# A change to a kernel

A Trainium2 kernel in Tile. Each change is traced through the code before it is run; then its result is given, and at the end why.

## The inputs

From the reference program:

~~~python
D_MODEL = 2048
BATCH = 1
SEQ = 256
DEPTH = 2
MIX_WIDTH = 2048
CONV_WIDTH = 1024
CONV_KERNEL = 31
MOBA_HEADS = 8
MOBA_HEAD_DIM = 128
MOBA_WIDTH = MOBA_HEADS * MOBA_HEAD_DIM
MOBA_BLOCK = 256
MOBA_TOPK = 3
MOBA_QCHUNK = 32
EVEN_IN = 3 * CONV_WIDTH + 4 * MOBA_WIDTH
DSA_HEADS = 16
DSA_HEAD_DIM = 128
DSA_WIDTH = DSA_HEADS * DSA_HEAD_DIM
Q_LORA = 512
KV_LORA = 256
IDX_HEADS = 16
IDX_DIM = 64
DSA_TOPK_MAX = 256
DSA_QCHUNK = 128
ODD_IN = Q_LORA + KV_LORA + IDX_DIM + IDX_HEADS + DSA_WIDTH
N_EVEN = (DEPTH + 1) // 2
N_ODD = DEPTH // 2
EPS = 1e-6
DEPTH_2 = 1
N_DN_HEADS = 8
DN_HEAD_DIM = 128
DN_WIDTH = N_DN_HEADS * DN_HEAD_DIM
N_FOURIER_GROUPS = 8
FOURIER_GROUP_DIM = 128
FOURIER_WIDTH = N_FOURIER_GROUPS * FOURIER_GROUP_DIM
CONV_WIDTH_2 = 5
CHUNK = 64
D_FF = 4 * D_MODEL
N_BRANCHES = 2
SPLIT_SIZES = (DN_WIDTH, DN_WIDTH, DN_WIDTH, DN_WIDTH, FOURIER_WIDTH, 4 * N_DN_HEADS, N_BRANCHES * D_MODEL)
IN_WIDTH = int(sum(SPLIT_SIZES))
def setup_inputs(seed=0):
    out = dict(first_inputs(seed))
    for name, value in second_inputs(seed + 1).items():
        if name != "x":
            out[name + "_2"] = value
    return out
def setup_inputs(seed=0):
    import zlib
    import numpy as np
    out = dict(_drawn_inputs(seed))
    spreads = {}
    factors = {'even_norm': 7.755,
     'even_b_glu': 8.0,
     'even_b_dw': 6.25,
     'even_conv_ln_g': 8.0,
     'even_conv_ln_b': 8.0,
     'even_b_pw': 7.255,
     'odd_norm': 4.294,
     'odd_q_norm': 5.846,
     'odd_kv_norm': 8.0,
     'odd_ik_ln_g': 5.805,
     'odd_ik_ln_b': 6.809,
     'g_mix_2': 4.341,
     'g_dn_head_2': 22.498,
     'g_mlp_2': 12.021,
     'g_final_2': 8.425}
    for name, (base, spread) in spreads.items():
        noise = np.random.default_rng([zlib.crc32(name.encode()), seed]).standard_normal(out[name].shape)
        drawn = base * np.exp(spread * noise) if base else spread * noise
        out[name] = jnp.asarray(drawn.astype(out[name].dtype))
    for name, factor in factors.items():
        out[name] = (out[name] * factor).astype(out[name].dtype)
    return out
~~~

## The kernel

This version passes the check below. Parts that the changes do not touch are left out, as marked.

~~~python
import math
from functools import partial
from contextlib import ExitStack
import numpy as np
import concourse.bass as bass
import concourse.tile as tile
from concourse import mybir
from concourse._compat import with_exitstack
F32 = mybir.dt.float32
F32R = mybir.dt.float32r
BF16 = mybir.dt.bfloat16
AF = mybir.ActivationFunctionType
ALU = mybir.AluOpType
AX = mybir.AxisListType
PSUM = bass.MemoryType.PSUM
P = 128
T = 256
D = 2048
EPS = 1e-6
NEG = -1e30
GONE = -3e38
# ... lines 22 to 27 stand in the diff
    ("final_norm", 16), ("g_mix", 16), ("g_mlp", 16), ("g_head", 1), ("w_dw", 248), ("conv_w", 120),
]
COL_AT = {}
_n = 0
for _k, _w in COLS:
    COL_AT[_k] = (_n, _w)
    _n += _w
NCOLS = _n
@with_exitstack
def body(ctx: ExitStack, tc: tile.TileContext, I, out, stop=None, dbg=None):
    nc = tc.nc
    cst = ctx.enter_context(tc.tile_pool(name="cst", bufs=1))
    wp = ctx.enter_context(tc.tile_pool(name="wp", bufs=3))
    act = ctx.enter_context(tc.tile_pool(name="act", bufs=4))
    tmp = ctx.enter_context(tc.tile_pool(name="tmp", bufs=2))
    pan = ctx.enter_context(tc.tile_pool(name="pan", bufs=2, space=PSUM))
    pms = ctx.enter_context(tc.tile_pool(name="pms", bufs=4, space=PSUM))
    g0 = cst.tile([P, 16], F32, name="g0")
    with tc.high_priority():
        nc.sync.dma_start(g0, I["cols"][:, 0:16])
    cols = cst.tile([P, NCOLS], F32, name="cols")
    nc.gpsimd.dma_start(cols, I["cols"])
    kons = cst.tile([P, 128 + 384], F32, name="kons")
    nc.gpsimd.dma_start(kons, I["kons"])
    ident = kons[:, 0:128]
    cmask = kons[:, 128:512]
    ones = cst.tile([P, P], F32, name="ones")
    nc.vector.memset(ones, 1.0)
    eps = cst.tile([P, 1], F32, name="eps")
    nc.vector.memset(eps, EPS)
    def col(name, j, n=1):
        o, _ = COL_AT[name]
        return cols[:, o + j : o + j + n]
    blk = ExitStack()
    b1 = blk.enter_context(tc.tile_pool(name="b1", bufs=1))
    xres = b1.tile([P, 2, D], F32, name="xres")
    def ms(name, tag="ms"):
        return pms.tile([P, 512], F32, name=name, tag=tag, bufs=2)
    def mb(name):
        return ms(name, "mb")
    def ps_panel(name):
        return pan.tile([P, 2, 512], F32, name=name, tag="pan")
    aside, due = [], [0.0]
    def split_w(raw, nk, ncol, name):
        with tc.high_priority():
            hi = wp.tile([P, WK, 512], F32R, name=f"wh_{name}", tag="wh", bufs=WB)
            lo = wp.tile([P, WK, 512], F32R, name=f"wl_{name}", tag="wl", bufs=WB)
            h, l = hi[:, :nk, :ncol], lo[:, :nk, :ncol]
            nc.scalar.copy(h, raw)
# ... lines 77 to 89 left out
    def gemm(W, c0, ncol, kts, xs, mode, ps, before=None):
        n = len(kts)
        at = 0
        rk = 2 if before else RK
        for s in range(0, n, rk):
# ... lines 95 to 98 left out
            with tc.high_priority():
                raw = wp.tile([P, RK, 512], F32, name=f"wr_{uid[0]}", tag="wr", bufs=RB)
                nc.sync.dma_start(
                    raw[:, : len(grp), :ncol],
                    W[grp[0] * P : (grp[-1] + 1) * P, c0 : c0 + ncol].rearrange(
# ... lines 104 to 106 left out
            for u in range(0, len(grp), WK):
                sub = grp[u : u + WK]
                wh, wl = split_w(raw[:, u : u + len(sub), :ncol], len(sub), ncol, f"{uid[0]}_{u}")
                for k, kt in enumerate(sub):
                    xh, xl = xs(kt)
                    first, last = at == 0, at == n - 1
                    at += 1
# ... lines 114 to 120 left out
                    else:
                        for j in range((ncol + P - 1) // P):
                            m = min(P, ncol - j * P)
                            o = ps[:m, j // 2, (j % 2) * T : (j % 2 + 1) * T]
                            c = slice(j * P, j * P + m)
                            st = first and j % 2 == 0
                            nc.tensor.matmul(o, wh[:, k, c], xh, start=st, stop=False, skip_group_check=True)
                            nc.tensor.matmul(o, wh[:, k, c], xl, start=False, stop=False, skip_group_check=True)
                            nc.tensor.matmul(o, wl[:, k, c], xh, start=False, stop=last, skip_group_check=True)
    def panel_pair(name, dt=F32R, tag="x"):
        h = act.tile([P, 4, T], dt, name=f"{name}h", tag=f"{tag}h")
        l = act.tile([P, 4, T], dt, name=f"{name}l", tag=f"{tag}l")
        return h, l
    def lookup(pairs):
        return lambda kt: (pairs[kt // 4][0][:, kt % 4, :], pairs[kt // 4][1][:, kt % 4, :])
    def split(hi, lo, src):
        nc.scalar.copy(hi, src)
        nc.vector.tensor_sub(lo, src, hi.bitcast(F32))
    def rsqrt_of(o, ss, n, add=EPS):
        uid[0] += 1
        w = ss.shape[1]
        pool = here[0] if w > 2 else tmp
        a = pool.tile([P, w], F32, name=f"rs_{uid[0]}", tag=f"rs{w}", bufs=1 if w > 2 else 2)
        nc.vector.tensor_scalar(a, ss, 1.0 / n, add, op0=ALU.mult, op1=ALU.add)
        nc.scalar.activation(o, a, AF.Abs_reciprocal_sqrt)
        nc.vector.tensor_mul(a, a, o)
        nc.vector.scalar_tensor_tensor(a, a, -0.5, o, ALU.mult, ALU.mult)
        nc.vector.scalar_tensor_tensor(o, a, 1.5, o, ALU.add, ALU.mult)
    def row_bcast(r, name):
        rb = cst.tile([P, 512], F32, name=name, tag="rbc", bufs=2)
        ps = ms(f"{name}_ps")
        for tt in range(2):
            dg = tmp.tile([P, P], F32, name=f"{name}_dg{tt}", tag="dg")
# ... lines 154 to 180 left out
    def attend(name, qT, kT, v0, v1, bias, scale):
# ... lines 182 to 184 left out
        S = b1.tile([P, 384], F32, name=f"{name}_S", tag="att_s", bufs=2)
        nc.vector.tensor_add(S, s[:, 0:384], bias)
        m = b1.tile([P, 8], F32, name=f"{name}_m", tag="att_m", bufs=2)
        cut = (slice(0, 128), slice(128, 384))
        for tt in range(2):
            nc.vector.tensor_reduce(m[:, tt : tt + 1], S[:, cut[tt]], AX.X, ALU.max)
        nc.vector.tensor_scalar(m[:, 2:4], m[:, 0:2], -scale, None, op0=ALU.mult)
        for tt in range(2):
# ... lines 193 to 197 left out
        for tt in range(2):
# ... lines 199 to 208 left out
    def out_proj(W, kts, xs, name, gain, res, old=None):
# ... lines 210 to 212 left out
        for p in range(4):
# ... lines 214 to 216 left out
            for tt in range(2):
                nc.vector.tensor_add(res[:, tt, c], ps[:, tt, :], old(tt, p))
                sq = tmp.tile([P, 512], BF16, name=f"{name}_sq{p}{tt}", tag="sq")
                nc.scalar.activation(sq, res[:, tt, c], AF.Square, accum_out=ss[:, tt, p : p + 1])
            pr = panel_pair(f"{name}_x{p}")
# ... lines 222 to 237 left out
    e0 = start.enter_context(tc.tile_pool(name="ev0", bufs=1))
    xp = []
    acc = e0.tile([P, 4, T], F32, name="sumsq")
    def load_x(p):
        raw = e0.tile([P, 4, T], F32, name=f"xraw{p}", tag="xraw", bufs=4)
        pr = panel_pair(f"x0_{p}")
# ... lines 244 to 254 left out
        else:
            sq = e0.tile([P, 4, T], F32, name=f"xsq{p}", tag="xsq", bufs=2)
# ... lines 257 to 262 left out
    ps = ms("ev_ss")
# ... lines 264 to 269 left out
    ps = ms("ev_rt_ps")
    for tt in range(2):
        nc.tensor.transpose(ps[:, tt * P : (tt + 1) * P], rb[:, tt * P : (tt + 1) * P], ident)
    for tt in range(2):
        nc.scalar.copy(rt[:, tt : tt + 1], ps[:, tt * P : tt * P + 1])
    start.close()
    with tc.tile_pool(name="ev", bufs=2) as ev:
# ... lines 277 to 308 left out
        for lst, c0, nm in ((q, 3072, "q"), (k, 4096, "k")):
# ... lines 310 to 322 left out
        for tt in range(2):
# ... lines 324 to 345 left out
        for p in range(2):
            nc.vector.tensor_tensor(cacc[p], cacc[p], mu[:, None, :].to_broadcast([P, 4, T]), op=ALU.subtract)
            sq = u[p]
# ... lines 349 to 393 left out
    with tc.tile_pool(name="od", bufs=2) as od:
        W = I["odd_w_in"]
        ps = ps_panel("cq")
        gemm(W, 0, 512, K16, xs, "A", ps)
        st = od.tile([P, 24], F32, name="od_st", tag="st", bufs=1)
        def rms_scale(ps, c0, n, at):
            for tt in range(2):
                sq = tmp.tile([P, 512], BF16, name=f"lsq{at}{tt}", tag="sq")
# ... lines 402 to 410 left out
        for tt in range(2):
# ... lines 412 to 415 left out
        ps = ps_panel("ckv")
# ... lines 417 to 419 left out
        for tt in range(2):
# ... lines 421 to 424 left out
        for tt in range(2):
# ... lines 426 to 433 left out
        for tt in range(2):
            a = lat2[:, tt, 256:320]
            nc.vector.tensor_scalar(a, a, st[:, 10 + tt : 11 + tt], None, op0=ALU.subtract)
            nc.scalar.activation(lat2[:, tt, 320:384], a, AF.Square, accum_out=st[:, 12 + tt : 13 + tt])
        rsqrt_of(st[:, 14:16], st[:, 12:14], 64)
        for tt in range(2):
            a = lat2[:, tt, 256:320]
            nc.vector.tensor_scalar(lat2[:, tt, 320:384], a, st[:, 14 + tt : 15 + tt], None, op0=ALU.mult)
            nc.vector.tensor_scalar(a, a, st[:, 14 + tt : 15 + tt], None, op0=ALU.mult)
        transposed_pair(kvp, [lat2[:, 0, :], lat2[:, 1, :]], lambda kt: col("kv_norm", kt), 0, 2)
        ips = ms("ikT_ps")
        for tt in range(2):
            nc.tensor.transpose(ips[:, tt * P : (tt + 1) * P], lat2[:, tt, 256:384], ident)
        ikT = od.tile([P, T], F32, name="ikT", tag="ikT", bufs=1)
        nc.scalar.activation(ikT, ips[:, 0:T], AF.Identity, scale=col("ik_g", 0), bias=col("ik_b", 0))
# ... lines 449 to 451 left out
        for p in range(2):
            ps = ps_panel(f"iq{p}")
            gemm(I["odd_w_iq"], p * 512, 512, [0, 1, 2, 3], cqs, "B", ps)
            t = od.tile([P, 4, T], F32, name=f"iq_{p}", tag="oq")
            nc.scalar.copy(t.rearrange("p (a b) t -> p a (b t)", a=2), ps)
            iq.append(t)
        sc = od.tile([P, 384], F32, name="sc", tag="sc", bufs=1)
        for h in range(16):
            t = iq[h // 8][:, (h % 8) // 2, :]
            b = (h % 2) * 64
            ps = (ms if h % 2 else mb)(f"ix{h}")
# ... lines 463 to 467 left out
            for tt, c in ((0, slice(0, 128)), (1, slice(128, 384))):
                nc.vector.scalar_tensor_tensor(
                    sc[:, c], rl[:, c], iw[:, tt, h : h + 1], prev[:, c], ALU.mult, ALU.add
                )
        m8 = od.tile([P, 2, 8], F32, name="m8", tag="m8", bufs=1)
        for _ in range(8):
            for tt, c in ((0, slice(0, 128)), (1, slice(128, 384))):
                nc.vector.max(out=m8[:, tt, :], in_=sc[:, c])
                nc.vector.match_replace(out=sc[:, c], in_to_replace=m8[:, tt, :], in_values=sc[:, c], imm_value=GONE)
        nc.vector.tensor_scalar(sc, sc, GONE / 2, NEG, op0=ALU.is_gt, op1=ALU.mult)
        nc.vector.tensor_add(sc, sc, cmask)
        sg = []
        for p in range(4):
            ps = ps_panel(f"og{p}")
            gemm(W, 848 + p * 512, 512, K16, xs, "B", ps)
# ... lines 483 to 485 left out
            sg.append(t)
        yp = []
        for p in range(4):
            ps = ps_panel(f"oq{p}")
            gemm(I["odd_w_qb"], p * 512, 512, [0, 1, 2, 3], cqs, "B", ps)
            q = od.tile([P, 4, T], F32, name=f"oq_{p}", tag="oq")
            nc.scalar.copy(q.rearrange("p (a b) t -> p a (b t)", a=2), ps)
            ps = ps_panel(f"ok{p}")
            gemm(I["uk"], p * 512, 512, [0, 1], kvs, "B", ps)
            k = od.tile([P, 4, T], F32, name=f"ok_{p}", tag="ok")
            nc.scalar.copy(k.rearrange("p (a b) t -> p a (b t)", a=2), ps)
            ps = ps_panel(f"ov{p}")
            gemm(I["uv"], p * 512, 512, [0, 1], kvs, "A", ps)
            v = od.tile([P, 2, 512], F32, name=f"ov_{p}", tag="ov")
            nc.scalar.copy(v, ps)
            pr = panel_pair(f"y1_{p}", tag="y")
            for j in range(4):
# ... lines 503 to 507 left out
                split(pr[0][:, j, :], pr[1][:, j, :], sg[p][:, j, :])
            yp.append(pr)
    mid = blk.enter_context(tc.tile_pool(name="mid", bufs=1))
    fnb = mid.tile([P, D], F32, name="fnb")
    nc.gpsimd.dma_start(fnb, I["final_norm"].partition_broadcast(P))
    fgm = cst.tile([P, 16], F32, name="fgm")
    nc.vector.tensor_mul(fgm, col("final_norm", 0, 16), col("g_mix", 0, 16))
    xp, ss = out_proj(I["odd_w_out"], K16, lookup(yp), "oo", lambda kt: fgm[:, kt : kt + 1], xres)
# ... lines 516 to 518 left out
    dr = ctx.enter_context(tc.tile_pool(name="dr", bufs=1, space=bass.MemoryType.DRAM))
    x2d = dr.tile([P, 2, D], F32, name="x2d")
    rf = rstd_of(ss, "fin1")
    ss = cst.tile([P, 2, 4], F32, name="x2_ss", tag="ss", bufs=2)
    for p in range(4):
        c = slice(p * 512, (p + 1) * 512)
        for tt in range(2):
            nc.vector.scalar_tensor_tensor(xres[:, tt, c], xres[:, tt, c], rf[:, tt : tt + 1], fnb[:, c], ALU.mult, ALU.mult)
            sq = tmp.tile([P, 512], BF16, name=f"x2_sq{p}{tt}", tag="sq")
            nc.scalar.activation(sq, xres[:, tt, c], AF.Square, accum_out=ss[:, tt, p : p + 1])
        nc.gpsimd.dma_start(x2d[:, :, c], xres[:, :, c])
    r2 = rstd_of(ss, "mix")
    rt = cst.tile([P, 2], F32, name="b2_rt")
    nc.vector.tensor_mul(rt, rf, r2)
    rb = row_bcast(rt, "b2_rb")
    blk.close()
    xs = lookup(xp)
    gated = dr.tile([8, P, 4, T], F32, name="gated")
    zd = dr.tile([2, P, 4, T], F32, name="zd")
# ... lines 538 to 559 stand in the diff
            pre = b2.tile([P, 4, T], F32, name=f"{name}_pre", tag="pre", bufs=2)
            mul_rows(pre, ps, rb)
            return pre
        def convolved(c0, ft0, name):
# ... lines 564 to 570 stand in the diff
                for j in range(4):
                    nc.vector.scalar_tensor_tensor(
                        cv[:, j, a:b], pre[:, j, a + o : b + o], col("conv_w", (ft0 + j) * 5 + s), cv[:, j, a:b],
# ... lines 574 to 590 stand in the diff
            gemm(W, 5120, 32, K16, xs, "B", ps)
            sc = ef("scal_sb", (32, T))
            nc.vector.tensor_tensor(sc, ps[:32, 0, 0:T], rb[:32, 0:T], op=ALU.mult)
            tp = ms("scal_tp")
# ... lines 595 to 604 stand in the diff
            nc.scalar.activation(l, u, AF.Ln)
            nc.vector.tensor_scalar(c, u, -1.0, None, op0=ALU.add)
            nc.vector.tensor_tensor(c, e, c, op=ALU.subtract)
            nc.vector.reciprocal(m, u)
# ... lines 609 to 686 stand in the diff
            N3, S3, U3 = sq3(N), sq3(S), sq3(U)
            for c in range(B - 1, 0, -1):
                w = [64, c, B - c]
                nc.vector.tensor_tensor(
                    U3[:, 0:c, c:B], N3[:, 0:c, c : c + 1].to_broadcast(w), S3[:, c : c + 1, c:B].to_broadcast(w), op=ALU.mult
# ... lines 692 to 736 stand in the diff
                for step in range(2):
                    tt = step if d == 0 else 1 - step
                    src = V[:, tt, :]
                    if step:
# ... lines 741 to 747 stand in the diff
                    wp_ = mb(f"{n}_w{d}{tt}")
                    for h in range(4):
                        nc.tensor.matmul(
                            four(wp_)[:, h, :], X[d][:, 2 * h + tt, :], src[:, h * P : (h + 1) * P], start=True, stop=True
                        )
# ... lines 753 to 789 stand in the diff
            os_.append(delta(hf, q, k, v))
        for p in range(2):
            z = projected(3072 + p * 512, f"z{p}")
            nc.scalar.activation(z, z, AF.Silu)
            nc.gpsimd.dma_start(zd[p], z)
        for p in range(8):
            g = projected(5152 + p * 512, f"g{p}")
            nc.scalar.activation(g, g, AF.Sigmoid)
            nc.gpsimd.dma_start(gated[p], g)
        dft = b2.tile([P, 1024], F32, name="dft", tag="A", bufs=2)
        nc.gpsimd.dma_start(dft, I["dft"][:, 0:1024])
        dft = dft.rearrange("p (t s c) -> p t s c", t=2, s=2)
        cs = ef("dft_d", (P, 256))
        nc.gpsimd.dma_start(cs, I["dft"][:, 1024:1280])
        frp, opp = [], []
        for p in range(2):
            ps = ps_panel(f"f{p}")
            gemm(W, 4096 + p * 512, 512, K16, xs, "B", ps)
            f = b2.tile([P, 4, T], F32, name=f"f{p}_sb", tag="pre", bufs=2)
            nc.scalar.copy(f.rearrange("p (a b) t -> p a (b t)", a=2), ps)
            pr = (dslot(f"fr{p}h", F32R), dslot(f"fr{p}l", F32R))
            for g in range(4):
                xc = ms(f"xc{p}{g}")
                X2 = ef(f"X2{p}{g}")
                for tt in range(2):
                    nc.tensor.matmul(
                        xc[:, tt * T : (tt + 1) * T], f[:, g, tt * P : (tt + 1) * P], cs, start=True, stop=True
                    )
                    nc.scalar.activation(
                        X2[:, tt * T : (tt + 1) * T], xc[:, tt * T : (tt + 1) * T], AF.Copy, scale=rt[:, tt : tt + 1]
                    )
                fo = ms(f"fo{p}{g}")
                for i, (tt, s) in enumerate(((0, 0), (0, 1), (1, 0), (1, 1))):
                    nc.tensor.matmul(
                        fo[:, 0:T], X2[:, tt * T + s * P : tt * T + (s + 1) * P], dft[:, tt, s, :], start=i == 0, stop=i == 3
                    )
                split(pr[0][:, g, :], pr[1][:, g, :], fo[:, 0:T])
            frp.append(pr)
        for p in range(2):
# ... lines 829 to 835 stand in the diff
        for p in range(4):
            t = []
            for i, (w, pairs, nm) in enumerate((("w_dn_up_2", opp, "a"), ("w_fourier_2", frp, "f"))):
                ps = ps_panel(f"y{nm}{p}")
                gemm(I[w], p * 512, 512, list(range(8)), lookup(pairs), "B", ps)
                g = b2.tile([P, 4, T], F32, name=f"gb{nm}{p}", tag="pre", bufs=2)
                nc.sync.dma_start(g, gated[4 * i + p])
                nc.vector.tensor_tensor(
                    g.rearrange("p (a b) t -> p a (b t)", a=2), ps, g.rearrange("p (a b) t -> p a (b t)", a=2), op=ALU.mult
                )
                t.append(g)
            nc.vector.tensor_add(t[0], t[0], t[1])
            pr = panel_pair(f"y2_{p}", tag="y")
            split(*pr, t[0])
            yp.append(pr)
        if stop == "mix":
            return
    mp = ctx.enter_context(tc.tile_pool(name="mp", bufs=1))
# ... lines 854 to 859 left out
    xp, ss = out_proj(I["w_o_2"], K16, lookup(yp), "wo", lambda kt: col("g_mlp", kt), xres, old_x)
# ... lines 861 to 866 left out
    def up(g, p):
        n = f"u{g}{p}"
        ps = ps_panel(n)
        gemm(I["w_mlp_up_2"], (4 * g + p) * 512, 512, K16, xs, "B", ps)
        r = mp.tile([P, 4, T], F32, name=f"{n}_r", tag="relu", bufs=2)
        nc.scalar.activation(r.rearrange("p (a b) t -> p a (b t)", a=2), ps, AF.Relu)
        nc.vector.tensor_mul(r, r, r)
        if g % 2 == 0:
            pr = panel_pair(n, tag="y")
        else:
            pr = (mp.tile([P, 4, T], F32R, name=f"{n}h", tag="hh", bufs=4),
                  mp.tile([P, 4, T], F32R, name=f"{n}l", tag="hl", bufs=4))
        split(*pr, r)
        return pr
    fs = cst.tile([P, 2, 4], F32, name="fs", tag="ss", bufs=2)
    def down(g, p, hs):
        ps = ps_panel(f"dn{g}{p}")
        base = 16 * g
        gemm(I["w_mlp_down_2"], p * 512, 512, [base + i for i in range(16)], lambda kt: hs(kt - base), "A", ps)
        c = slice(p * 512, (p + 1) * 512)
        for tt in range(2):
            nc.vector.scalar_tensor_tensor(
                xres[:, tt, c], ps[:, tt, :], rm2[:, tt : tt + 1], xres[:, tt, c], ALU.mult, ALU.add
            )
            if g == 3:
                sq = tmp.tile([P, 512], BF16, name=f"fsq{p}{tt}", tag="sq")
                nc.scalar.activation(sq, xres[:, tt, c], AF.Square, accum_out=fs[:, tt, p : p + 1])
    cur = [up(0, p) for p in range(4)]
    for g in range(4):
        nxt = []
        for p in range(4):
            if g < 3:
                nxt.append(up(g + 1, p))
# ... lines 900 to 902 left out
    for p in range(4):
        c = slice(p * 512, (p + 1) * 512)
        gb = mp.tile([P, 512], F32, name=f"gf_bc{p}", tag="gf", bufs=4)
        nc.gpsimd.dma_start(gb, I["g_final"][c].partition_broadcast(P))
        for tt in range(2):
            nc.vector.scalar_tensor_tensor(xres[:, tt, c], xres[:, tt, c], r[:, tt : tt + 1], gb, ALU.mult, ALU.mult)
            nc.sync.dma_start(out[tt * P : (tt + 1) * P, c], xres[:, tt, c])
def _consts():
    ident = np.eye(P)
    i = np.arange(P)[:, None]
    j = np.arange(256)[None, :]
    m0 = np.where(j[:, :128] <= i, 0.0, NEG)
    m1 = np.where(j <= i + 128, 0.0, NEG)
# ... lines 916 to 926 stand in the diff
    s = 1.0 / math.sqrt(T * P)
    ct = (np.cos(ang) * s).reshape(2, P, T)
    st = (-np.sin(ang) * s).reshape(2, P, T)
    d = np.arange(P)
    angd = 2 * np.pi * (np.outer(d, d) % P) / P
    dft = np.concatenate([ct[0], st[0], ct[1], st[1], np.cos(angd), np.sin(angd)], axis=1)
    return {k: np.ascontiguousarray(v, dtype=np.float32) for k, v in (("kons", kons), ("kons2", kons2), ("dft", dft))}
def layouts(inp):
    a = {k: np.asarray(v) for k, v in inp.items()}
    c = np.ascontiguousarray
    col = lambda v: v.reshape(-1, P).T
# ... lines 938 to 944 left out
    vec = {k: col(v) for k, v in vec.items()}
    vec["ik_g"] = np.concatenate([a["odd_ik_ln_g"][0]] * 2)[:, None]
    vec["ik_b"] = np.concatenate([a["odd_ik_ln_b"][0]] * 2)[:, None]
    vec["w_dw"] = a["even_w_dw"][0].reshape(31, 8, P).transpose(2, 1, 0).reshape(P, 248)
    vec["conv_w"] = a["conv_w_2"][0].reshape(5, 24, P).transpose(2, 1, 0).reshape(P, 120)
    d = {
        "x": c(x), "xT": c(x.T.reshape(16, P, T).transpose(1, 0, 2)),
        "cols": c(np.concatenate([vec[k] for k, _ in COLS], axis=1)),
        "uk": c(a["odd_w_uk"][0].transpose(2, 0, 1).reshape(256, 2048)),
        "uv": c(a["odd_w_uv"][0].transpose(1, 0, 2).reshape(256, 2048)),
        "adt": c(np.concatenate([a[k][0] for k in ("a_log_fwd_2", "a_log_bwd_2", "dt_bias_fwd_2", "dt_bias_bwd_2")])),
# ... lines 956 to 962 left out
def kernel(**inputs):
# ... lines 964 to 967 left out
    aps = {
        k: nc.dram_tensor(f"in_{k}", v.shape, mybir.dt.from_np(v.dtype), kind="ExternalInput").ap()
# ... lines 970 to 976 left out
~~~

## The check

Each version is built for the chip and then run in the instruction-level simulator with its race detector on. The run must end, and the outputs must be finite and agree with the reference within bounds. A version can fail by a data race, a semaphore race, a deadlock, NaN or inf, wrong values, a read of memory that it has not written, or a refusal by the build. The simulator fills memory that was never written with NaN and refuses most reads of bytes that still belong to an earlier tile. Tile gives a tile its slot at its first write; tiles of one tag take their slots in the order in which the code first writes them, while other ready work may be reordered; a deadlock over slots is found when the kernel is built.

## Change 1, to the kernel above

~~~diff
--- before.py
+++ after.py
@@ -22,6 +22,7 @@
 RK, RB = 2, 5
 WK, WB = 2, 3
 PACE = 1.4
+DB = 7
 COLS = [
     ("even_norm", 16), ("b_glu", 16), ("b_dw", 8), ("ln_g", 8), ("ln_b", 8), ("b_pw", 8),
     ("odd_norm", 16), ("q_norm", 4), ("kv_norm", 2), ("ik_g", 1), ("ik_b", 1),
@@ -538,22 +539,38 @@
     with tc.tile_pool(name="b2", bufs=1) as b2:
         here[0] = b2
         W = I["w_in_2"]
-        k2 = b2.tile([P, 1664], F32, name="k2")
-        nc.gpsimd.dma_start(k2, I["kons2"])
+        k2 = b2.tile([P, 896], F32, name="k2")
+        nc.gpsimd.dma_start(k2, I["kons2"][:, 0:896])
         tri = [k2[:, 0:384], k2[:, 384:768]]
-        strict = [k2[:, 768:896], k2[:, 896:1024]]
-        nid = k2[:, 1024:1152]
-        lv = [[k2[:, 1152:1280], k2[:, 1280:1408]], [k2[:, 1408:1536], k2[:, 1536:1664]]]
+        lv = [k2[:, 768:832], k2[:, 832:896]]
+        k2r = b2.tile([P, 6, P], F32R, name="k2r")
+        stage = b2.tile([P, 512], F32, name="k2_in", tag="ef", bufs=2)
+        nc.gpsimd.dma_start(stage, I["kons2"][:, 896:1408])
+        nc.scalar.copy(k2r[:, 0:4, :].rearrange("p a c -> p (a c)"), stage)
+        nc.scalar.copy(k2r[:, 4, :], ones)
+        nc.scalar.copy(k2r[:, 5, :], ident)
+        strict, after = [k2r[:, 0, :], k2r[:, 1, :]], [k2r[:, 2, :], k2r[:, 3, :]]
+        ones_r, ident_r = k2r[:, 4, :], k2r[:, 5, :]
+        B, GS = 32, P * P + P
+        scr = [dr.tile([16 * GS], F32, name=f"scr{i}") for i in range(3)]
+        as_mats = lambda t: t.rearrange("(g e) -> g e", e=GS)[:, 0 : P * P].rearrange("g (p c) -> p g c", c=P)
+        as_blocks = lambda t: t.rearrange("(n e) -> n e", e=GS // 4)[:, 0 : B * P].rearrange("n (j c) -> n j c", c=P)[:, :, 0:B]
+        zero = b2.tile([P, 4, T], F32, name="zero", tag="pre", bufs=2).rearrange("p a t -> p (a t)")
+        nc.gpsimd.memset(zero, 0.0)
+        for t in scr[1:]:
+            for c0 in range(0, 16 * GS // P, 688):
+                nc.gpsimd.dma_start(t.rearrange("(p c) -> p c", p=P)[:, c0 : c0 + 688], zero[:, 0:688])
         adt = b2.tile([P, 32], F32, name="adt")
         nc.gpsimd.dma_start(adt, I["adt"].partition_broadcast(P))
-        bet = b2.tile([P, 2, 16], F32, name="bet")
-        dec = b2.tile([P, 2, 16], F32, name="dec")
+        lnb = b2.tile([P, 2, 16], F32, name="lnb")
+        dech = b2.tile([P, 2, 16], F32R, name="dech")
+        decl = b2.tile([P, 2, 16], F32, name="decl")
         def ef(name, shape=(P, 512)):
-            return b2.tile(list(shape), F32, name=name, tag="ef", bufs=3)
+            return b2.tile(list(shape), F32, name=name, tag="ef", bufs=2)
         def de(name, shape=(P, 512)):
-            return b2.tile(list(shape), F32, name=name, tag="de", bufs=6)
+            return b2.tile(list(shape), F32, name=name, tag="de", bufs=4)
         def dslot(name, dt=F32):
-            return b2.tile([P, 4, T], dt, name=name, tag="d", bufs=8)
+            return b2.tile([P, 4, T], dt, name=name, tag="d", bufs=DB)
         def projected(c0, name):
             ps = ps_panel(name)
             gemm(W, c0, 512, K16, xs, "B", ps)
@@ -564,7 +581,7 @@
             pre = projected(c0, name)
             cv = dslot(f"{name}_cv")
             for j in range(4):
-                nc.vector.tensor_scalar(cv[:, j, :], pre[:, j, :], col("conv_w", (ft0 + j) * 5 + 2), None, op0=ALU.mult)
+                nc.scalar.activation(cv[:, j, :], pre[:, j, :], AF.Copy, scale=col("conv_w", (ft0 + j) * 5 + 2))
             for s in (0, 1, 3, 4):
                 o = s - 2
                 a, b = max(0, -o), T - max(0, o)
@@ -574,17 +591,6 @@
                         ALU.mult, ALU.add,
                     )
             nc.scalar.activation(cv, cv, AF.Silu)
-            return cv
-        def l2_normed(cv, scale, name):
-            for a in range(2):
-                v = cv[:, 2 * a : 2 * a + 2, :].rearrange("p a t -> p (a t)")
-                sq = ef(f"{name}_sq{a}")
-                nc.scalar.activation(sq, v, AF.Square)
-                ps = ms(f"{name}_ss{a}")
-                nc.tensor.matmul(ps, ones, sq, start=True, stop=True)
-                r = ef(f"{name}_r{a}")
-                rsqrt_of(r, ps, 1)
-                nc.vector.scalar_tensor_tensor(v, v, scale, r, ALU.mult, ALU.mult)
             return cv
         def decays():
             ps = ps_panel("scal")
@@ -595,10 +601,10 @@
             for tt in range(2):
                 nc.tensor.transpose(tp[:, tt * 32 : (tt + 1) * 32], sc[:, tt * P : (tt + 1) * P], ident[:32, :32])
             v = tp[:, 0:64].rearrange("p (t c) -> p t c", t=2)
-            nc.scalar.activation(bet, v[:, :, 0:16], AF.Sigmoid)
-            w = b2.tile([P, 6, 2, 16], F32, name="soft")
+            w = b2.tile([P, 6, 2, 32], F32, name="soft")
             a, e, u, l, c, m = (w[:, i] for i in range(6))
-            nc.vector.tensor_tensor(a, v[:, :, 16:32], adt[:, None, 16:32].to_broadcast([P, 2, 16]), op=ALU.add)
+            nc.vector.tensor_scalar(a[:, :, 0:16], v[:, :, 0:16], -1.0, None, op0=ALU.mult)
+            nc.vector.tensor_tensor(a[:, :, 16:32], v[:, :, 16:32], adt[:, None, 16:32].to_broadcast([P, 2, 16]), op=ALU.add)
             nc.scalar.activation(e, a, AF.Abs)
             nc.scalar.activation(e, e, AF.Exp, scale=-1.0)
             nc.vector.tensor_scalar(u, e, 1.0, None, op0=ALU.add)
@@ -609,78 +615,99 @@
             nc.vector.tensor_mul(c, c, m)
             nc.vector.tensor_add(l, l, c)
             nc.vector.scalar_tensor_tensor(l, a, 0.0, l, ALU.max, ALU.add)
+            nc.vector.tensor_scalar(lnb, l[:, :, 0:16], -1.0, None, op0=ALU.mult)
             ea = b2.tile([P, 16], F32, name="ealog")
             nc.scalar.activation(ea, adt[:, 0:16], AF.Exp)
             nc.vector.scalar_tensor_tensor(
-                dec, l, -1.0, ea[:, None, :].to_broadcast([P, 2, 16]), ALU.mult, ALU.mult
+                c[:, :, 0:16], l[:, :, 16:32], -1.0, ea[:, None, :].to_broadcast([P, 2, 16]), ALU.mult, ALU.mult
             )
+            split(dech, decl, c[:, :, 0:16])
         def delta(hf, q, k, v):
             n = f"d{hf}"
+            yt = lambda name, tag: act.tile([P, 4, T], F32, name=name, tag=tag)
+            ksq = yt(f"{n}_ksq", "yh")
+            nc.scalar.activation(ksq, k, AF.Square)
+            ps = mb(f"{n}_kss")
+            for h in range(4):
+                for tt in range(2):
+                    nc.tensor.matmul(
+                        ps[:, 4 * tt + h : 4 * tt + h + 1], ksq[:, h, tt * P : (tt + 1) * P], ones[:, 0:1],
+                        start=True, stop=True,
+                    )
+            kn = b2.tile([P, 4, 8], F32, name=f"{n}_kn", tag="kn", bufs=2)
+            e, r, s_, w = (kn[:, i, :] for i in range(4))
+            nc.vector.tensor_scalar(e, ps[:, 0:8], EPS, None, op0=ALU.add)
+            nc.scalar.activation(r, e, AF.Abs_reciprocal_sqrt)
+            nc.vector.tensor_mul(w, e, r)
+            nc.vector.scalar_tensor_tensor(w, w, -0.5, r, ALU.mult, ALU.mult)
+            nc.vector.scalar_tensor_tensor(r, w, 1.5, r, ALU.add, ALU.mult)
+            nc.vector.tensor_mul(s_, r, r)
+            nc.vector.tensor_mul(w, e, r)
             V = dslot(f"{n}_V").rearrange("p a (b c) -> p (a b c)", b=2).rearrange("p (t f) -> p t f", t=2)
             for tt in range(2):
                 ps = mb(f"{n}_vt{tt}")
                 for h in range(4):
                     nc.tensor.transpose(ps[:, h * P : (h + 1) * P], v[:, h, tt * P : (tt + 1) * P], ident)
-                nc.scalar.copy(V[:, tt, :], ps)
-            blocks = lambda t: t.rearrange("p a (b c) -> p (a b c)", b=2).rearrange("p (h u c) -> p h u c", h=4, u=2)
-            Rd = [blocks(dslot(f"{n}_Rd{d}")) for d in range(2)]
-            Ro = blocks(act.tile([P, 4, T], F32, name=f"{n}_Ro", tag="yl"))
+                for h in range(4):
+                    c = slice(h * P, (h + 1) * P)
+                    nc.scalar.activation(V[:, tt, c], ps[:, c], AF.Copy, scale=w[:, 4 * tt + h : 4 * tt + h + 1])
+            Rd = [b2.tile([P, 4, 384], F32, name=f"{n}_R{d}", tag="R", bufs=2) for d in range(2)]
             Aw = [b2.tile([P, 4, 384], F32, name=f"{n}_A{d}", tag="A", bufs=2) for d in range(2)]
+            diag = [Rd[0][:, :, 128:384], Rd[1][:, :, 0:256]]
+            diag = [t.rearrange("p h (u c) -> p h u c", u=2) for t in diag]
+            off = [Rd[0][:, :, 0:128], Rd[1][:, :, 256:384]]
+            cuts = ((slice(0, 256), slice(256, 384)), (slice(0, 128), slice(128, 384)))
             for h in range(4):
                 G = de(f"{n}_G{h}")
                 H = de(f"{n}_H{h}")
                 for t, o in ((k, G), (q, H)):
-                    ps = mb(f"{n}_gh{h}{o is H}")
+                    ps = ms(f"{n}_gh{h}{o is H}")
+                    for i, (jt, it) in enumerate(((0, 1), (0, 0), (1, 1), (1, 0))):
+                        nc.tensor.matmul(
+                            ps[:, i * P : (i + 1) * P], k[:, h, jt * P : (jt + 1) * P], t[:, h, it * P : (it + 1) * P],
+                            start=True, stop=True,
+                        )
                     for jt in range(2):
-                        nc.tensor.matmul(
-                            ps[:, jt * T : (jt + 1) * T], k[:, h, jt * P : (jt + 1) * P], t[:, h, :], start=True, stop=True
-                        )
-                    nc.scalar.copy(o, ps)
-                Gb = G.rearrange("p (b c) -> p b c", c=P)
-                nc.vector.tensor_tensor(
-                    Gb[:, 0::3, :], Gb[:, 0::3, :], nid[:, None, :].to_broadcast([P, 2, P]), op=ALU.mult
-                )
+                        c = slice(jt * T, (jt + 1) * T)
+                        nc.scalar.activation(o[:, c], ps[:, c], AF.Copy, scale=s_[:, 4 * jt + h : 4 * jt + h + 1])
                 for d in range(2):
                     hd = d * 8 + 4 * hf + h
-                    cut = (slice(0, 256), slice(256, 384)) if d == 0 else (slice(0, 128), slice(128, 384))
-                    gm = de(f"{n}_gm{h}{d}", (P, 384))
+                    cut = cuts[d]
+                    gm = []
+                    for w in (dech.bitcast(F32), decl):
+                        g = b2.tile([P, 384], F32R, name=f"{n}_gm{h}{d}{len(gm)}", tag="gm", bufs=3)
+                        for tt in range(2):
+                            nc.scalar.activation(g[:, cut[tt]], tri[d][:, cut[tt]], AF.Copy, scale=w[:, tt, hd : hd + 1])
+                        gm.append(g)
+                    ps = mb(f"{n}_D{h}{d}")
+                    far, at, dg = (
+                        (slice(256, 384), slice(0, 128), slice(128, 384)) if d == 0
+                        else (slice(0, 128), slice(256, 384), slice(0, 256))
+                    )
+                    for g in gm:
+                        nc.tensor.matmul(ps[:, 0:384], strict[d], g, start=g is gm[0], stop=False, skip_group_check=True)
+                    for g in gm:
+                        nc.tensor.matmul(ps[:, at], ones_r, g[:, far], start=False, stop=False, skip_group_check=True)
+                    nc.tensor.matmul(
+                        ps[:, dg].rearrange("p (u c) -> p u c", u=2), ident_r, after[d][:, None, :].to_broadcast([P, 2, P]),
+                        start=False, stop=True, skip_group_check=True,
+                    )
+                    F = de(f"{n}_F{h}{d}", (P, 384))
                     for tt in range(2):
-                        nc.gpsimd.tensor_scalar(
-                            gm[:, cut[tt]], tri[d][:, cut[tt]], dec[:, tt, hd : hd + 1], None, op0=ALU.mult
-                        )
-                    ps = mb(f"{n}_D{h}{d}")
-                    nc.tensor.matmul(ps[:, 0:384], strict[d], gm, start=True, stop=False, skip_group_check=True)
-                    far = gm[:, 256:384] if d == 0 else gm[:, 0:128]
-                    nc.tensor.matmul(ps[:, 128:256], ones, far, start=False, stop=True, skip_group_check=True)
-                    F = de(f"{n}_F{h}{d}", (P, 384))
-                    nc.scalar.activation(F, ps[:, 0:384], AF.Exp)
-                    for tt in range(2):
-                        nc.vector.scalar_tensor_tensor(
-                            F[:, cut[tt]], F[:, cut[tt]], bet[:, tt, hd : hd + 1], tri[d][:, cut[tt]], ALU.mult, ALU.mult
-                        )
-                    Fb = F.rearrange("p (b c) -> p b c", c=P)
-                    nc.vector.tensor_tensor(Rd[d][:, h, :, :], Fb[:, 0::2, :], Gb[:, 0::3, :], op=ALU.mult)
-                    nc.vector.tensor_tensor(Ro[:, h, d, :], Fb[:, 1, :], Gb[:, 1 + d, :], op=ALU.mult)
-                    hc = (slice(0, 256), slice(384, 512)) if d == 0 else (slice(0, 128), slice(256, 512))
-                    for tt in range(2):
-                        nc.gpsimd.tensor_tensor(Aw[d][:, h, cut[tt]], F[:, cut[tt]], H[:, hc[tt]], op=ALU.mult)
-            B = 32
-            rs_d = dr.tile([64, B * B], F32, name=f"{n}_rs")
-            xs_d = dr.tile([64, B * B], F32, name=f"{n}_xs")
-            ts_d = dr.tile([64, B * B], F32, name=f"{n}_ts")
-            view = lambda t, d, b: t.rearrange("(d g b) (j i) -> d b j g i", d=2, b=4, j=B)[d, b]
+                        nc.scalar.activation(F[:, cut[tt]], ps[:, cut[tt]], AF.Exp, bias=lnb[:, tt, hd : hd + 1])
+                    c = slice(d * P, d * P + 384)
+                    nc.vector.tensor_mul(Rd[d][:, h, :], F, G[:, c])
+                    nc.vector.tensor_mul(Aw[d][:, h, :], F, H[:, c])
+            nc.scalar.activation(q, q, AF.Square, scale=(P * EPS) ** 0.5)
+            mats = [as_mats(t) for t in scr]
             for d in range(2):
-                for b in range(4):
-                    s = slice(b * B, (b + 1) * B)
-                    nc.gpsimd.dma_start(
-                        view(rs_d, d, b), Rd[d][s, :, :, b * B : (b + 1) * B].rearrange("p h u c -> p (h u) c")
-                    )
-            yt = lambda name, tag: act.tile([P, 4, T], F32, name=name, tag=tag)
+                for u in range(2):
+                    nc.gpsimd.dma_start(mats[0][:, d * 8 + u : (d + 1) * 8 : 2, :], diag[d][:, :, u, :])
             flat = lambda t: t.rearrange("p a t -> p (a t)")
             N, S, U = flat(yt(f"{n}_N", "yh")), flat(yt(f"{n}_S", "yl")), flat(yt(f"{n}_U", "yh"))
             sq3 = lambda t, a=0, b=64: t[a:b, :].rearrange("p (j i) -> p j i", j=B)
-            nc.gpsimd.dma_start(N[0:32, :], rs_d[0:32, :])
-            nc.gpsimd.dma_start(U[32:64, :], rs_d[32:64, :])
+            nc.gpsimd.dma_start(sq3(N, 0, 32), as_blocks(scr[0])[0:32])
+            nc.gpsimd.dma_start(sq3(U, 32, 64), as_blocks(scr[0])[32:64])
             nc.vector.tensor_copy(sq3(N, 32, 64), sq3(U, 32, 64).rearrange("p j i -> p i j"))
             nc.gpsimd.memset(S[0:64, :], 0.0)
             nc.gpsimd.memset(S[0:64, 0 : B * B : B + 1], 1.0)
@@ -692,45 +719,62 @@
                 )
                 nc.vector.tensor_tensor(S3[:, 0:c, c:B], S3[:, 0:c, c:B], U3[:, 0:c, c:B], op=ALU.subtract)
             nc.vector.tensor_copy(U3, S3.rearrange("p j i -> p i j"))
-            for t, lo, hi in ((xs_d, S, U), (ts_d, U, S)):
-                nc.gpsimd.dma_start(t[0:32, :], lo[0:32, :])
-                nc.gpsimd.dma_start(t[32:64, :], hi[32:64, :])
+            for t, lo, hi in ((scr[1], S, U), (scr[2], U, S)):
+                nc.gpsimd.dma_start(as_blocks(t)[0:32], sq3(lo, 0, 32))
+                nc.gpsimd.dma_start(as_blocks(t)[32:64], sq3(hi, 32, 64))
             X, Tr = [], []
             for d in range(2):
-                for lst, src, tag in ((X, xs_d, "yh"), (Tr, ts_d, "yl")):
+                for lst, m, tag in ((X, mats[1], "yh"), (Tr, mats[2], "yl")):
                     t = flat(yt(f"{n}_{tag}{d}", tag)).rearrange("p (g c) -> p g c", c=P)
-                    nc.gpsimd.memset(t, 0.0)
-                    for b in range(4):
-                        s = slice(b * B, (b + 1) * B)
-                        nc.gpsimd.dma_start(t[s, :, s], view(src, d, b))
+                    nc.gpsimd.dma_start(t, m[:, d * 8 : (d + 1) * 8, :])
                     lst.append(t)
             four = lambda t: t.rearrange("p (g c) -> p g c", c=P)
+            eight = lambda t: t.rearrange("p (g c) -> p g c", c=64)
+            pairs_ = lambda t: t.rearrange("p g (w x c) -> p g w x c", w=2, x=2)
             for d in range(2):
-                R8 = Rd[d].rearrange("p h u c -> p (h u) c")
-                for g in (slice(0, 4), slice(4, 8)):
-                    for level in range(2):
-                        zp = mb(f"{n}_z{d}{g.start}{level}")
-                        for i in range(4):
-                            nc.tensor.matmul(
-                                four(zp)[:, i, :], R8[:, g.start + i, :], Tr[d][:, g.start + i, :], start=True, stop=True
-                            )
-                        Z = de(f"{n}_Z{d}{g.start}{level}")
-                        nc.vector.tensor_tensor(
-                            four(Z), four(zp), lv[d][level][:, None, :].to_broadcast([P, 4, P]), op=ALU.mult
-                        )
-                        xp_ = mb(f"{n}_xz{d}{g.start}{level}")
-                        for i in range(4):
-                            nc.tensor.matmul(
-                                four(xp_)[:, i, :], four(Z)[:, i, :], X[d][:, g.start + i, :], start=True, stop=True
-                            )
-                        if level == 0:
-                            tp_ = mb(f"{n}_tz{d}{g.start}")
-                            for i in range(4):
-                                nc.tensor.matmul(
-                                    four(tp_)[:, i, :], X[d][:, g.start + i, :], four(Z)[:, i, :], start=True, stop=True
-                                )
-                            nc.vector.tensor_tensor(Tr[d][:, g, :], Tr[d][:, g, :], four(tp_), op=ALU.subtract)
-                        nc.vector.tensor_tensor(X[d][:, g, :], X[d][:, g, :], four(xp_), op=ALU.subtract)
+                R8 = lambda g: diag[d][:, g // 2, g % 2, :]
+                x = d
+                zp = mb(f"{n}_z{d}")
+                for g in range(8):
+                    nc.tensor.matmul(
+                        eight(zp)[:, g, :], R8(g), pairs_(Tr[d])[:, g, :, x, :], start=True, stop=True
+                    )
+                Z = flat(yt(f"{n}_Z{d}", "yl")).rearrange("p (g c) -> p g c", c=P)
+                nc.gpsimd.memset(pairs_(Z)[:, :, :, 1 - x, :], 0.0)
+                nc.vector.tensor_tensor(
+                    pairs_(Z)[:, :, :, x, :], eight(zp).rearrange("p g (w c) -> p g w c", w=2),
+                    lv[d].rearrange("p (w c) -> p w c", w=2)[:, None, :, :].to_broadcast([P, 8, 2, 32]), op=ALU.mult,
+                )
+                xp_ = mb(f"{n}_xz{d}")
+                for g in range(8):
+                    nc.tensor.matmul(
+                        eight(xp_)[:, g, :], Z[:, g, :], pairs_(X[d])[:, g, :, 1 - x, :], start=True, stop=True
+                    )
+                s, a0 = slice(64 * d, 64 * d + 64), (0, 96)[d]
+                tp_ = mb(f"{n}_tz{d}")
+                t8 = tp_[:, 0:256].rearrange("p (g c) -> p g c", c=32)
+                for g in range(8):
+                    nc.tensor.matmul(
+                        t8[: 64 * (d + 1), g, :], X[d][s, g, 0 : 64 * (d + 1)], Z[s, g, a0 : a0 + 32], start=True, stop=True
+                    )
+                nc.vector.tensor_tensor(Tr[d][s, :, a0 : a0 + 32], Tr[d][s, :, a0 : a0 + 32], t8[s], op=ALU.subtract)
+                v4 = pairs_(X[d])[:, :, :, 1 - x, :]
+                nc.vector.tensor_tensor(v4, v4, eight(xp_).rearrange("p g (w c) -> p g w c", w=2), op=ALU.subtract)
+                o = slice(64 * (1 - d), 64 * (1 - d) + 64)
+                zp = mb(f"{n}_z2{d}")
+                for g in range(8):
+                    nc.tensor.matmul(
+                        eight(zp)[: 64 * (2 - d), g, :], R8(g)[s, 0 : 64 * (2 - d)], Tr[d][s, g, s], start=True, stop=True
+                    )
+                Z2 = flat(yt(f"{n}_Y{d}", "yl")).rearrange("p (g c) -> p g c", c=P)
+                for c in range(d + 1):
+                    nc.scalar.copy(Z2[o, :, 64 * c : 64 * c + 64], eight(zp)[o])
+                xp_ = mb(f"{n}_x2{d}")
+                for g in range(8):
+                    nc.tensor.matmul(
+                        eight(xp_)[: 64 * (d + 1), g, :], Z2[o, g, 0 : 64 * (d + 1)], X[d][o, g, o], start=True, stop=True
+                    )
+                nc.vector.tensor_tensor(X[d][s, :, o], X[d][s, :, o], eight(xp_)[s], op=ALU.subtract)
             Ws = []
             for d in range(2):
                 ws = [None, None]
@@ -741,7 +785,7 @@
                         yp_ = mb(f"{n}_y{d}")
                         for h in range(4):
                             nc.tensor.matmul(
-                                four(yp_)[:, h, :], Ro[:, h, d, :], four(ws[1 - tt])[:, h, :], start=True, stop=True
+                                four(yp_)[:, h, :], off[d][:, h, :], four(ws[1 - tt])[:, h, :], start=True, stop=True
                             )
                         src = de(f"{n}_v{d}")
                         nc.vector.tensor_tensor(src, V[:, tt, :], yp_, op=ALU.subtract)
@@ -753,37 +797,43 @@
                     ws[tt] = de(f"{n}_W{d}{tt}")
                     nc.scalar.copy(ws[tt], wp_)
                 Ws.append(ws)
-            o = b2.tile([P, 4, T], F32, name=f"{n}_o", tag="o", bufs=2)
+            o = dslot(f"{n}_o")
             for a in range(2):
                 ps = mb(f"{n}_O{a}")
                 for e in range(2):
                     h = 2 * a + e
                     oc = ps[:, e * T : (e + 1) * T]
+                    o0, o1 = oc[:, 0:128], oc[:, 128:256]
                     jobs = (
-                        (0, 0, oc, Aw[0][:, h, 0:256]),
-                        (0, 1, oc[:, 128:256], Aw[0][:, h, 256:384]),
-                        (1, 1, oc, Aw[1][:, h, 128:384]),
-                        (1, 0, oc[:, 0:128], Aw[1][:, h, 0:128]),
+                        (0, 0, o1, Aw[0][:, h, 0:128]),
+                        (0, 0, o0, Aw[0][:, h, 128:256]),
+                        (0, 1, o1, Aw[0][:, h, 256:384]),
+                        (1, 0, o0, Aw[1][:, h, 0:128]),
+                        (1, 1, o1, Aw[1][:, h, 128:256]),
+                        (1, 1, o0, Aw[1][:, h, 256:384]),
                     )
                     for i, (d, tt, dst, rhs) in enumerate(jobs):
                         nc.tensor.matmul(
-                            dst, Ws[d][tt][:, h * P : (h + 1) * P], rhs, start=e == 0 and i == 0, stop=i == 3,
+                            dst, Ws[d][tt][:, h * P : (h + 1) * P], rhs, start=e == 0 and i == 0, stop=i == 5,
                             skip_group_check=True,
                         )
                 sq = de(f"{n}_osq{a}")
-                nc.scalar.activation(sq, ps, AF.Square)
+                nc.scalar.activation(sq, ps, AF.Square, scale=P ** -0.5)
                 sp = mb(f"{n}_oss{a}")
-                nc.tensor.matmul(sp, ones, sq, start=True, stop=True)
+                nc.tensor.matmul(sp, ones, sq, start=True, stop=False)
+                nc.tensor.matmul(
+                    sp, ones, q[:, 2 * a : 2 * a + 2, :].rearrange("p a t -> p (a t)"), start=False, stop=True
+                )
                 r = de(f"{n}_or{a}")
-                rsqrt_of(r, sp, P)
+                rsqrt_of(r, sp, 1, P * EPS * EPS)
                 nc.vector.scalar_tensor_tensor(
                     o[:, 2 * a : 2 * a + 2, :].rearrange("p a t -> p (a t)"), ps, col("g_head", 0), r, ALU.mult, ALU.mult
                 )
             return o
         os_ = []
         for hf in range(2):
-            q = l2_normed(convolved(hf * 512, 4 * hf, f"q{hf}"), 128 ** -0.5, f"q{hf}")
-            k = l2_normed(convolved(1024 + hf * 512, 8 + 4 * hf, f"k{hf}"), 1.0, f"k{hf}")
+            q = convolved(hf * 512, 4 * hf, f"q{hf}")
+            k = convolved(1024 + hf * 512, 8 + 4 * hf, f"k{hf}")
             v = convolved(2048 + hf * 512, 16 + 4 * hf, f"v{hf}")
             if hf == 0:
                 decays()
@@ -829,7 +879,7 @@
             z = b2.tile([P, 4, T], F32, name=f"z{p}_back", tag="pre", bufs=2)
             nc.sync.dma_start(z, zd[p])
             nc.vector.tensor_mul(os_[p], os_[p], z)
-            pr = (dslot(f"op{p}h", F32R), dslot(f"op{p}l", F32R))
+            pr = panel_pair(f"op{p}")
             split(*pr, os_[p])
             opp.append(pr)
         yp = []
@@ -916,11 +966,10 @@
     kons = np.concatenate([ident, m0, m1], axis=1)
     c = np.arange(P)[None, :]
     iu, il, one = (i <= c) * 1.0, (i >= c) * 1.0, np.ones((P, P))
-    b32, b64 = (i // 32, c // 32), (i // 64, c // 64)
-    l1 = ((b32[0] % 2 == 1) & (b32[1] == b32[0] - 1)) * 1.0
-    l2 = ((b64[0] == 1) & (b64[1] == 0)) * 1.0
+    half = np.arange(64)[None, :] // 32 * 2
+    l0, l1 = (i // 32 == half + 1) * 1.0, (i // 32 == half) * 1.0
     kons2 = np.concatenate(
-        [iu, one, iu, il, one, il, (i > c) * 1.0, (i < c) * 1.0, 1.0 - ident, l1, l2, l1.T, l2.T], axis=1
+        [one, iu, iu, il, il, one, l0, l1, (i > c) * 1.0, (i < c) * 1.0, (i > c) * NEG, (i < c) * NEG], axis=1
     )
     t = np.arange(T)
     ang = 2 * np.pi * (np.outer(t, t) % T) / T
~~~

### Trace

1. The diff in order.
 - `DB = 7` sizes tag `d`.
 - `k2` shrinks to 896 columns. `k2r` is new, F32R [P,6,128], staged through tag `ef`.
 - Three DRAM tiles `scr` have 16·GS elements each, and two of them are zeroed.
 - `bet` becomes `lnb`, and `dec` becomes `dech`/`decl`.
 - Tag `ef` goes from 3 to 2 bufs, tag `de` from 6 to 4, tag `d` from 8 to 7.
 - `l2_normed` goes; `decays` widens `w` to 32 columns.
 - `delta` gets k norms (`kn`), scaled V, tags `R` and `gm`, a new block order, new PSUM groups in `mb`, DRAM blocking, and half-width merges with Z tiles in `yl`.
 - `o` moves to tag `d`. The output has six jobs per head, and q² is folded into the norm sum.
 - `op` pairs move to tags `xh`/`xl`.
 - `kons2` is rebuilt.

2. Constants. `one, iu, iu` take 0:384, `il, il, one` take 384:768, `l0` 768:832, `l1` 832:896, and the four 128-wide masks 896:1408. `stage` takes 512 columns, which matches. `strict` gets the 0/1 masks and `after` gets the NEG ones. Every part of `k2r` (0:4, 4, 5) has a writer.

3. Do the DRAM views stay in bounds? GS = 16512 and GS/4 = 4128 = 32·128+32, so block n = 4g+b starts at row 32b, column 32b of matrix g. For b=3 the last element read is 12384+31·128+31 = 16383, inside the 16384 written ones. The pad is never read. Zeroing covers 2064 columns per partition in chunks at 0, 688 and 1376, each 688 of the 1024 zeroed columns. The indices `d*8+u+2h` agree on both sides. Bounds hold.

4. Decay matrix for d=0. Blocks are (0,1),(0,0),(1,1). `strict[0]` gives the sum over k>m, and `iu` restricts it to k<=n. Block 0 takes the tile-0 tail from `one` plus `ones_r` times `gm[256:384]`, the tile-1 head. `ident_r` adds NEG where m>n on 128:384, so Exp gives 0 there. d=1 mirrors this with at=256:384, far=0:128, dg=0:256. Only the first matmul of the bank has start=True, so the later ones accumulate over 0:384. This agrees with the zero-region rule in the Trainium skill's PSUM page.

5. Algebra of the norms. `s_` = 1/|k_j|² scales rows j of G and H, and `w` = e·r = |k| scales V. The system is solved for |k|·W, and H divides it out. For q, mean(o²)+P·EPS·|q|²+P·EPS² is the old expression multiplied through by P·(|q|²+EPS). The scale `(P*EPS)**0.5` inside Square and `P*EPS*EPS` as the add supply it. `lnb` = -softplus(-b) = ln sigmoid(b), used as the bias at partition j, the place where `bet` stood. `w` is rebound in the `gm` loop only after V has used it.

6. Tags `yh`/`yl`, 4 slots each. `yh` takes ksq, N, U, X0, X1, and ksq is dead by X1. `yl` takes S, Tr0, Tr1, Z0, then Y0 (S is dead), Z1 (Tr0 is dead after the d=0 z2 matmuls), and Y1 (Z0 or another dead tile). There is room. Tag `d`: o0 and o1 plus four `fr` tiles are 6 live of 7. `op` in `xh`/`xl` begins after the last `xs` gemm, so slots are free.

7. Tag `de` with 4 slots. Per head: G, H, F0, F1, four in all. The next head's G waits for the products of this head, and nothing circular appears.

8. Tag `de` in the W part, with the slots counted. d=0 step 0 writes W00. Step 1 writes `src` v0 and then W01. v0 is dead after the `wp_` matmuls. d=1 writes W11, then v1 in the freed slot. At that moment W00, W01, W11 and v1 are live, 4 of 4. W10 is copied from `wp_` after those matmuls have read v1, so it takes v1's slot. Live now: W00, W01, W11, W10, the whole tag.

9. Does any W die before the next `de` tile? The output loop for a=0 reads `Ws[d][tt][:, h * P : (h + 1) * P]` for h=0,1. For a=1 it reads the same four tiles for h=2,3. All four therefore live until the a=1 matmuls. Between them stands `sq = de(f"{n}_osq{a}")` for a=0, first written by the Square activation. It is a fifth `de` tile and must wait for the a=1 matmuls.

10. Can the a=1 matmuls run ahead? They write `mb(f"{n}_O1")`. Tag `mb` has bufs=2, and its first-write order is O0, oss0, O1, oss1. oss0 is written by `nc.tensor.matmul(sp, ones, sq, ...)`, which needs sq0. The cycle is: sq0 needs a W slot, the W slot needs the O1 matmuls, O1 must come after oss0, and oss0 needs sq0. Suppose that order is dropped and O1 goes early. Then O0 and O1 hold both `mb` slots. O0 is held until the final `scalar_tensor_tensor` reads `ps`, which needs r from oss0, and oss0 has no slot. The cycle closes both ways. With the old 6 slots, sq0 and r0 had the two spare ones.

11. Remaining places. In the level-two merge for d=0, lhsT is `R8(g)[0:64, 0:128]` and the output has 128 rows, of which rows 64:128 are copied to `Z2[o]`. For d=1, K starts at partition 64 and the output rows are 0:64. The vector operands start in matching partitions. The kns matmuls write separate columns, each complete with one matmul, and `first_mm` clears only bits. The diagonal of R is now kept, but the block solve reads only strictly upper entries, `lv` masks the rest in the first merge, and the level-two merge copies only the rows `o`. No engine or memory rule is broken in the printed lines.

12. Weighing. One fault was found: tag `de` at 4 bufs is full of W tiles when `osq0` is needed, and no schedule frees one. It arises in the first half (hf=0) and does not depend on data. Slot cycles are found when the kernel is built, so it precedes any numerical result. The forecast is a deadlock.

Verdict before the run: it deadlocks (chance of passing: 5 in 100).

### Result

The version deadlocked.

~~~text
DeadlockException: Deadlock detected!
Tile d1_gm011_10497 (needed by I-10498, InstActivation from kernel.py::680) is waiting for a slot of tag 'gm' of pool 'b2' (bufs=3); all of that tag's slots are held by d1_gm000_10477, d1_gm001_10480, d1_gm010_10494.
Tile v1_pre_10395 (needed by I-10396, InstTensorTensor from kernel.py::162) is waiting for a slot of tag 'pre' of pool 'b2' (bufs=2); all of that tag's slots are held by k1_pre_10130, q1_pre_9865.
Tile z1_11196 (needed by I-11203, InstMatmult from kernel.py::128) is waiting for a slot of tag 'pan' of pool 'pan' (bufs=2); all of that tag's slots are held by v1_10154, z0_10951.
Tile wh_351_0_11289 (needed by I-11291, InstTensorCopy from kernel.py::77) is waiting for a slot of tag 'wh' of pool 'wp' (bufs=3); all of that tag's slots are held by wh_348_0_11199, wh_349_0_11229, wh_350_0_11259.
Tile wr_356_11442 (needed by I-11443, InstDMACopy from kernel.py::102) is waiting for a slot of tag 'wr' of pool 'wp' (bufs=5); all of that tag's slots are held by wr_351_11287, wr_352_11317, wr_353_11347, wr_354_11377, wr_355_11407.
Tile d0_osq0_9585 (needed by I-9586, InstActivation from kernel.py::821) is waiting for a slot of tag 'de' of pool 'b2' (bufs=4); all of that tag's slots are held by d0_W00_9534, d0_W01_9548, d0_W10_9569, d0_W11_9555.
If the tiles on a line above must be live at the same time, raise bufs= for their tag or give some of them another tag.
  line 1022, in kernel: with tile.TileContext(nc) as tc:
~~~

## Trying a fix

Steps 8 to 10 of the trace found this fault. The last tile line matches them: `d0_osq0_9585` waits for tag `de` (bufs=4), held by `d0_W00`, `d0_W01`, `d0_W10` and `d0_W11`. Scratch tiles need a slot outside these four; idle tag `ef` costs no space.

~~~diff
--- before.py
+++ after.py
@@ -818,5 +818,5 @@
                             skip_group_check=True,
                         )
-                sq = de(f"{n}_osq{a}")
+                sq = ef(f"{n}_osq{a}")
                 nc.scalar.activation(sq, ps, AF.Square, scale=P ** -0.5)
                 sp = mb(f"{n}_oss{a}")
@@ -825,5 +825,5 @@
                     sp, ones, q[:, 2 * a : 2 * a + 2, :].rearrange("p a t -> p (a t)"), start=False, stop=True
                 )
-                r = de(f"{n}_or{a}")
+                r = ef(f"{n}_or{a}")
                 rsqrt_of(r, sp, 1, P * EPS * EPS)
                 nc.vector.scalar_tensor_tensor(
~~~

Both `ef` slots are free inside `delta`, since `l2_normed` is gone and `scal_sb` is dead. `osq0` and `or0` take them, `O0` is then read out, and `O1` takes the slot of `oss0`; `osq1` reuses the slot of `osq0`. Later `dft_d` holds one slot and each `X2` tile takes the other in turn. Shapes are equal, so space does not grow. The risk left is a numeric or build fault that the deadlock hid. Chance of passing: 77 in 100.

The patched version passed the check.

The run confirms that the build ends and that the outputs pass; nothing was run on a chip. The patch cures the fault: both scratch tiles leave the full tag, and all of the change stays. By the code the first hunk breaks the cycle, though no run tested one alone. With only `sq` moved, `rsqrt_of` reads `oss0` into its own tile before it writes `or0`. `O1` can then take the slot of `oss0`, and its matmuls free the W slots, one of which serves `or0`. The second hunk alone would leave `osq0` waiting as before. What it gives up is that `dft_d` and `X2` now queue behind this scratch in `ef`.

## Why change 1 failed

The deciding rule is the check's own: a tile takes its slot at its first write, in code order within its tag. A tag filled by tiles with a later reader therefore cannot serve a tile which that reader has to wait for. Before the change, six `de` slots left two beyond the W tiles, enough for `sq` and `r`. The other waiting tiles belong to later work and are likely consequences.

On a chip. The build stops while the instructions are being ordered, so no program exists and nothing reaches a chip.

The trace in hindsight. The forecast was right, and steps 8 to 10 decided it. Recounted: GS is 16512, a quarter of it 4128, the last element read 16383, and 2064 columns per partition make three chunks of 688. The deadlock left the decay algebra of step 4, the norm algebra of step 5 and the merges of step 11 untested, since the build stopped. The patched version keeps those lines and passes, which supports them.

To carry over. When a change lowers bufs for a tag, count the tiles that a later loop iteration still reads, then add the first tile of that tag written in the earlier iteration. Check also whether a PSUM tag's first-write order keeps the later readers behind that tile.
